# A change to a kernel

A Trainium2 kernel in raw Bass. Each change is traced through the code before it is run; then its result is given, and at the end why.

## The inputs

From the reference program:

~~~python
D_MODEL = 1024
BATCH = 1
SEQ = 512
DEPTH = 1
CHUNK = 64
D_MIX = D_MODEL
D_POOL = D_MIX // 2
D_LRU = D_MIX - D_POOL
POOL_WINDOWS = (2, 4, 8, 16)
POOL_GROUPS = len(POOL_WINDOWS)
POOL_GW = D_POOL // POOL_GROUPS
LRU_HEADS = 8
LRU_HD = D_LRU // LRU_HEADS
CONV_W = 4
LRU_C = 8.0
PEER_HEADS = 8
PEER_NKEYS = 128
PEER_N = PEER_NKEYS * PEER_NKEYS
PEER_DKEY = 256
PEER_TOPK = 16
PEER_BLOCK = 128
LN_EPS = 1e-5
ALPHA = (2.0 * DEPTH) ** 0.25
BETA = (8.0 * DEPTH) ** -0.25
kernel_name = "hybrid_pool_rglru_peer_deepnorm_adaln"
_drawn_inputs = setup_inputs
def setup_inputs(seed: int = 0) -> dict:
    key = jax.random.key(seed)
    ks = jax.random.split(key, 32)
    f32 = jnp.float32
    D = D_MODEL
    L = DEPTH
    def nrm(k, shape, s):
        return jax.random.normal(k, shape, f32) * s
    gate_slots = jnp.repeat(jnp.array([0.0, 0.0, 1.0, 0.0, 0.0, 1.0], f32), D)
    a_c = jax.random.uniform(ks[15], (L, D_LRU), f32, 0.9, 0.999)
    a0 = a_c ** (1.0 / LRU_C)
    return {
        "x": nrm(ks[0], (BATCH, SEQ, D), 1.0),
        "c": nrm(ks[1], (BATCH, D), 1.0),
        "ln0_g": 1.0 + nrm(ks[2], (D,), 0.02),
        "ln0_b": nrm(ks[3], (D,), 0.02),
        "ada_w": nrm(ks[4], (L, D, 6 * D), 0.2 * D ** -0.5),
        "ada_b": gate_slots + nrm(ks[5], (L, 6 * D), 0.02),
        "w_in": nrm(ks[6], (L, D, D_POOL + 2 * D_LRU), D ** -0.5),
        "pool_w": nrm(ks[7], (L, POOL_GROUPS, POOL_GW, POOL_GW), POOL_GW ** -0.5),
        "pool_scale": 1.0 + nrm(ks[8], (L, D_POOL), 0.02),
        "conv_w": nrm(ks[9], (L, CONV_W, 1, D_LRU), CONV_W ** -0.5),
        "conv_b": nrm(ks[10], (L, D_LRU), 0.02),
        "lru_wa": nrm(ks[11], (L, LRU_HEADS, LRU_HD, LRU_HD), LRU_HD ** -0.5),
        "lru_ba": nrm(ks[12], (L, LRU_HEADS, LRU_HD), 0.02),
        "lru_wx": nrm(ks[13], (L, LRU_HEADS, LRU_HD, LRU_HD), LRU_HD ** -0.5),
        "lru_bx": nrm(ks[14], (L, LRU_HEADS, LRU_HD), 0.02),
        "lru_lambda": jnp.log(a0) - jnp.log1p(-a0),
        "w_out": nrm(ks[16], (L, D_MIX, D), BETA * D_MIX ** -0.5),
        "ln1_g": 1.0 + nrm(ks[17], (L, D), 0.02),
        "ln1_b": nrm(ks[18], (L, D), 0.02),
        "peer_wq": nrm(ks[19], (L, D, PEER_HEADS * PEER_DKEY), D ** -0.5),
        "peer_k1": nrm(ks[20], (L, PEER_NKEYS, PEER_DKEY // 2), (PEER_DKEY // 2) ** -0.5),
        "peer_k2": nrm(ks[21], (L, PEER_NKEYS, PEER_DKEY // 2), (PEER_DKEY // 2) ** -0.5),
        "peer_u": nrm(ks[22], (L, PEER_N, D), D ** -0.5),
        "peer_v": nrm(ks[23], (L, PEER_N, D), BETA),
        "ln2_g": 1.0 + nrm(ks[24], (L, D), 0.02),
        "ln2_b": nrm(ks[25], (L, D), 0.02),
    }
def setup_inputs(seed=0):
    import zlib
    import numpy as np
    out = dict(_drawn_inputs(seed))
    spreads = {}
    factors = {'lru_ba': 19.445, 'lru_bx': 5.725, 'ln2_g': 8.167, 'ln2_b': 8.021, 'pool_scale': 2.791}
    for name, (base, spread) in spreads.items():
        noise = np.random.default_rng([zlib.crc32(name.encode()), seed]).standard_normal(out[name].shape)
        drawn = base * np.exp(spread * noise) if base else spread * noise
        out[name] = __import__('jax').numpy.asarray(drawn.astype(out[name].dtype))
    for name, factor in factors.items():
        out[name] = (out[name] * factor).astype(out[name].dtype)
    return out
~~~

## The kernel

This version passes the check below. Parts that the changes do not touch are left out, as marked.

~~~python
from contextlib import ExitStack
import concourse.bass as bass
from concourse import mybir
from concourse.alu_op_type import AluOpType as ALU
F32 = mybir.dt.float32
F32R = mybir.dt.float32r
F16 = mybir.dt.float16
U32 = mybir.dt.uint32
I32 = mybir.dt.int32
ACT = mybir.ActivationFunctionType
AX = mybir.AxisListType
P = 128
D = 1024
KD = D // P
S = 512
TB = S // P
DENSE = TB - 1
SD = DENSE * P
# ... lines 19 to 24 left out
DK = 256
NK = 128
# ... lines 27 to 35 left out
NSPLIT = len(BY_VECTOR)
MOD_UPPER = 64
# ... lines 38 to 40 left out
GATE_BANKS = {4: 6, 5: 5}
# ... lines 42 to 51 left out
GT = 2
# ... lines 53 to 57 left out
CLOSE = 2
# ... lines 59 to 64 left out
TOK = 2
PAIRS = 4
STEPS = DENSE * 2 * 4
BATCH = PAIRS * TOK
BUFS = 4
STAGE_T = 64
NST = SD // STAGE_T
# ... lines 72 to 94 left out
Z_BANKS = 4
Y_BANKS = 7
# ... lines 97 to 109 left out
C_ID, C_IOTA, C_ONE, C_MEAN, C_EPS, C_CNT = 0, P, 2 * P, 3 * P, 3 * P + 1, 3 * P + 2
NCONST = C_CNT + NG * PAD_P
class Chain:
    def __init__(self, eng, sem, reg=None, per=0):
        self.eng, self.sem, self.reg, self.per, self.n = eng, sem, reg, per, 0
    def link(self, ins):
        ins.then_inc(self.sem, 1)
        self.n += 1
        self.eng.wait_ge(self.sem, self.n if self.reg is None else self.reg * self.per + self.n)
def build(nc, x, cols, rows, consts, ada_w, w_in, w_out, wq, pool_w, wa, wx, k1t, k2t, ut, u, v, out):
    ctx = ExitStack()
    with ctx:
        def sb(name, shape, dt=F32):
            return ctx.enter_context(nc.sbuf_tensor(name, shape, dt))
        def sem(name):
            return ctx.enter_context(nc.semaphore(name))
        gates = nc.dram_tensor("gates_dram", [NT // 2, P, NST, 2 * STAGE_T], F32, kind="Internal").ap()
        x_dram = nc.dram_tensor("x_between_dram", [TB, P, D], F32, kind="Internal").ap()
        early = nc.dram_tensor("early_dram", [T_EARLY, P, SD], F32, kind="Internal").ap()
        bank = [ctx.enter_context(nc.psum_tensor(f"bank{i}", [P, 512], F32)) for i in range(8)]
# ... lines 130 to 141 left out
        h_hi = sb("h_hi", [P, KD, S], F32R)
        pick_at = sb("pick_at", [P, PICKS], I32)
        pick_w, dots, pick_g = (sb(n, [P, PICKS]) for n in ("pick_w", "dots", "pick_g"))
        before = ExitStack()
# ... lines 146 to 148 left out
        xt = before.enter_context(nc.sbuf_tensor("xt", [P, TB, D], F32))
# ... lines 150 to 159 left out
        w_hi = sb("w_hi", [P, 2, 2, SD], F32R)
# ... lines 161 to 164 left out
        h_lo = sb("h_lo", [P, KD, S], F32R)
        sb("gap3", [P, 2048])
        h_nat = sb("h_nat", [P, D])
        picked = sb("picked", [P, D])
        w_raw = sb("w_raw", [P, 2 * GT, SD])
        st_last = sc[:, 0:24].rearrange("p (n s) -> p n s", n=4)
        GELU_AT = 21504
        gelu_out = arena[:, GELU_AT:GELU_AT + GT * SD].rearrange("p (g n) -> p g n", g=GT)
        ident = cst[:, C_ID:C_ID + P]
# ... lines 174 to 187 left out
        def carve(spec):
            at, got = 0, []
            for shape in spec:
# ... lines 191 to 193 left out
                a = arena[:, at:at + n]
# ... lines 195 to 199 left out
                at += n
            assert at <= ARENA, at
# ... lines 202 to 229 left out
        wT = tail[:, key_words + BUFS * hot_words:key_words + BUFS * hot_words + S]
        iT, wThl = (arena[:, a:a + S].bitcast(F16).rearrange("p (b n t) -> p b n t", n=2, t=BATCH)
                    for a in (ARENA - 2 * S, ARENA - S))
        late_ada = tuple(a.rearrange("p t d -> p (t d)").rearrange("p (k n) -> p k n", k=KD) for a in (xt, quad))
        i1T, i2T, wTh, wTl = iT[:, :, 0], iT[:, :, 1], wThl[:, :, 0], wThl[:, :, 1]
# ... lines 235 to 238 left out
        def last_v(j):
            return tuple(t[:, 4 * j:4 * j + 4, :].rearrange("p (m k) n -> p m (k n)", m=2) for t in (h_hi, h_lo))
        def last_w(j):
            return tuple(t.rearrange("p g k e -> p (g k e)")[:, 2 * j * SD:2 * (j + 1) * SD]
                         .rearrange("p (m n) -> p m n", m=2) for t in (u_hi, u_lo))
        s_x = [sem(f"x_landed{n}") for n in range(TB)]
        s_piece = [sem(f"piece_landed{n}") for n in range(SLOTS)]
        s_u = [sem(f"u_landed{n}") for n in range(RT)]
        s_v = [sem(f"v_pair_landed{n}") for n in range(2)]
        s_g = [sem(f"gate_pair_landed{n}") for n in range(2)]
        s_early = [sem(f"early_landed{n}") for n in range(2)]
        s_spill = [sem(f"early_stored{n}") for n in range(GT)]
        s_cst, s_col, s_rows, s_gatew, s_keys, s_out = (
            sem(n) for n in ("cst_landed", "col_landed", "rows_landed", "gatew_landed", "keys_landed",
                             "out_stored"))
        s_stage = [sem(f"stage_stored{n}") for n in range(2)]
        s_last = [sem(f"last_gates_stored{n}") for n in range(PARTS)]
        s_grow = sem("late_gate_block_summed")
        s_late = [sem(f"late_ada_landed{n}") for n in range(2)]
        s_tap = sem("last_tap_ready")
        (s_zero, s_silu, s_modmm, s_sc, s_aggr, s_sd, s_ln, s_tr, s_hfull_v, s_hfull_a, s_zmm, s_zev, s_poolmm, s_pooly,
         s_poolev, s_conv, s_gmm, s_sig, s_absl, s_expl, s_decay, s_a, s_th, s_bsq, s_sqrt,
         s_lru, s_part, s_gatein, s_rowg, s_ymm, s_yres, s_x0mul, s_x0) = (
            sem(n) for n in (
                "pads_zeroed", "silu_made", "mod_summed", "scales_ready", "stats_ready", "sd_ready",
                "normalised", "transposed", "h_full_by_vector", "h_full_by_scalar", "z_summed", "z_ready", "pool_summed", "pool_input_ready",
                "pool_ready", "conv_ready", "gate_summed", "gate_ready", "abs_lambda_ready", "exp_lambda_ready",
                "decay_ready", "a_ready", "tanh_ready", "b_square_ready", "b_root_ready",
                "lru_ready", "mod_part_ready", "gate_bias_landed", "gate_rows_ready", "y_summed", "y_read",
                "residual_scaled", "residual_ready"))
        (s_hmean, s_centre, s_qmm, s_qev, s_smm, s_sev, s_routed, s_e1e2, s_qsd,
         s_shift, s_exp, s_wt, s_hot, s_scmm, s_scev) = (
            sem(n) for n in (
                "head_mean_ready", "wq_centred", "q_summed", "q_ready", "scores_summed", "scores_ready",
                "scores_ranked", "experts_ready",
                "q_sd_ready", "values_shifted", "exp_ready", "weights_ready",
                "onehots_ready", "scatter_bank_full", "scatter_bank_read"))
        s_hhi, s_hlo, s_uhi, s_ulo, s_vhi, s_vlo, s_whi, s_wlo, s_keyof = (
            sem(n) for n in ("h_hi_ready", "h_lo_ready", "u_hi_ready", "u_lo_ready", "v_hi_ready", "v_lo_ready",
                             "weighted_hi_ready", "weighted_lo_ready", "key_table_ready"))
        s_amm, s_act, s_w, s_vmm, s_acc, s_zacc, s_fsd, s_frs = (
            sem(n) for n in ("expert_summed", "expert_gelu", "expert_weighted", "value_summed", "value_added",
                             "picked_zeroed", "final_sd_ready", "final_times_gain"))
        s_fin = [sem(f"output{n}_ready") for n in range(TB)]
        s_sqsum = sem("query_squares_summed")
# ... lines 284 to 289 stand in the diff
        s_nmean, s_ln0 = sem("mean_times_rstd"), sem("first_normalised")
        s_xs, s_xb, s_xl = sem("residual_stored"), sem("residual_back"), sem("last_residual_back")
        s_rows_of = [sem(f"picked_rows_landed{n}") for n in range(NBUF)]
        s_pick, s_used, s_hnmm, s_hnat, s_dotg, s_pickg = (
            sem(n) for n in ("picks_ready", "picked_rows_used", "natural_h_summed", "natural_h_ready", "dots_gelu",
                             "picks_weighted"))
        s_evict = sem("closing_bank_read")
        s_rstd, s_timesr = sem("final_rstd_ready"), sem("final_times_rstd")
        s_last_picked = sem("picked_sum_gated")
        s_scaled, s_resid = sem("residual_block_times_alpha"), sem("residual_half_added")
        s_cv, s_cl, s_cs, s_cg, s_cf, s_ff = (sem(n) for n in ("vector_step", "route_step", "softmax_step",
                                                         "late_gate_step", "final_step", "final_stats"))
        src = {"ada": ada_w, "win": w_in, "wout": w_out, "wq": wq}
        at_piece = {p: n for n, p in enumerate(PIECES)}
        win_order = [j for name, j in PIECES if name == "win"]
        def piece(name, j):
            return piece_buf[:, SLOT_OF[at_piece[(name, j)]]]
        def wait_piece(eng, name, j):
            n = at_piece[(name, j)]
            eng.wait_ge(s_piece[SLOT_OF[n]], 16 * SLOT_OF[:n + 1].count(SLOT_OF[n]))
        def used_up(n):
            name, j = PIECES[n]
            if name == "ada":
                return (s_modmm if j < NSPLIT else s_part), j + 1
            if name == "win":
                return s_wtlo, 4 * (win_order.index(j) + 1)
            if name == "wout":
                return s_ymm, 2 * TB
            return s_centre, 2 * (j + 1)
        def split_of(n):
# ... lines 320 to 324 left out
        def weights(n):
# ... lines 326 to 328 left out
            at = (h % 2) * DK + half * P
            return piece("wq", h // 2)[:, :, at:at + P]
        def tokens_of(stage_of):
            return (slice(0, TB * P), slice(0, SD), slice(SD, TB * P))[stage_of]
        def input_bank(stage_of, k):
            if stage_of == 2:
                return bank[BANKS_LAST[k]][:, k // 2 % 2 * P:(k // 2 % 2 + 1) * P]
            if stage_of == 1:
                return bank[BANKS_DENSE[k]][:, 0:SD]
# ... lines 338 to 347 left out
        def _(sp):
# ... lines 349 to 394 left out
            def store_part(half, n):
                store_gates(half // 2, half % 2, STORE_PARTS[n], s_last[n] if half == NST - 1 else s_stage[half % 2])
# ... lines 397 to 416 left out
            for n in range(T_SCATTER):
                load_u(0, T_RANK + n)
                half, nth = divmod(n + 1, PARTS)
                if nth == 0:
                    sp.wait_ge(s_scev, 4 + half * STAGE_T // 4)
# ... lines 422 to 424 left out
                if n == T_SCATTER - 2:
                    sp.wait_ge(s_stage[0], 16 * (PARTS * DENSE + 1))
# ... lines 427 to 436 left out
            sp.wait_ge(s_part, 11)
# ... lines 438 to 445 left out
            sp.wait_ge(s_scmm, 4 + SD // 4)
# ... lines 447 to 479 left out
        def _(pool):
# ... lines 481 to 489 left out
            def affine(n):
# ... lines 491 to 497 left out
                else:
                    pool.wait_ge(s_x0mul, n - 2 * TB + 1)
                    pool.tensor_tensor(x_of, x_of, row_b[:, cols_of], ALU.add).then_inc(s_x0, 1)
            def lo_weights(n):
                hi, lo = split_of(n)
                pool.wait_ge(s_wthi, n + 1)
                pool.tensor_tensor(lo, weights(n), hi.bitcast(F32), ALU.subtract).then_inc(s_wtlo, 1)
# ... lines 505 to 515 left out
            def centre(h):
                pool.wait_ge(s_hmean, h + 1)
                w = piece("wq", h // 2)[:, :, (h % 2) * DK:(h % 2 + 1) * DK]
                pool.tensor_tensor(w, w, hmean[:, h, :].unsqueeze(2).to_broadcast([P, KD, DK]), ALU.add
# ... lines 520 to 528 left out
            def sum_squares(h):
                pool.wait_ge(s_qev, 2 * h + 2)
                pool.tensor_tensor(sq[:, h % 2, 0], sq[:, h % 2, 0], sq[:, h % 2, 1], ALU.add).then_inc(s_sqsum, 1)
            for h in range(1, H):
                if h == 4:
                    pool.wait_ge(s_centre, 4)
                if h >= 4:
                    centre(h)
                if h > 1:
                    lo_weights(NZ + 2 * h)
                lo_weights(NZ + 2 * h + 1)
                sum_squares(h - 1)
            def split_u(i, c):
                pool.wait_ge(s_uhi, i * RT + (c + 1))
                for ks, done in ((slice(0, KD // 2), s_ulo_part), (slice(KD // 2, KD), s_ulo)):
                    pool.tensor_tensor(u_lo[:, c % GT, ks], u_raw[:, c % RT, ks], u_hi[:, c % GT, ks].bitcast(F32),
                                       ALU.subtract).then_inc(done, 1)
            split_u(0, 0)
            split_u(0, 1)
            sum_squares(H - 1)
            pool.wait_ge(s_wtlo, NZ + 2 * H)
            for n in range(4 * TB):
                split_u(0, GT + n)
                affine(n)
            with pool.Fori(4 * TB // RT, T_RANK // RT - 1) as i:
                for s in range(RT):
                    split_u(i, GT + s)
            for n in range(T_RANK - RT, T_RANK - 2):
                if GT + n == T_TURN:
                    pool.wait_ge(s_pick, 1)
# ... lines 559 to 564 stand in the diff
                    pool.wait_ge(s_used, n - NBUF + 1)
                pool.indirect_dma_start(row_buf(n), None, of, bass.IndirectOffsetOnAxis(ap=pick_at[:, k:k + 1], axis=0)
                                        ).then_inc(s_rows_of[n % NBUF], 16)
            v_rows = v.rearrange("t p d -> (t p) d")
            pool.wait_ge(s_pick, 1)
            pool.wait_ge(s_stage[0], 16 * (PARTS * DENSE + 1))
            pool.wait_ge(s_w, 1)
            for n in range(2):
                fetch(n)
            pool.wait_ge(s_part, 12)
            for n in range(2, 2 * PICKS):
                fetch(n)
            for o in range(OUTS):
                tb, cols_of = o // 2, slice(o % 2 * DH, (o % 2 + 1) * DH)
                pool.wait_ge(s_scaled, tb + 1)
                pool.wait_ge(s_evict, o + 1)
                pool.tensor_tensor(x_back[:, tb, cols_of], x_back[:, tb, cols_of], quad[:, tb, cols_of], ALU.add
                                   ).then_inc(s_resid, 1)
            pool.wait_ge(s_rows, 96)
            for tb in range(DENSE - 1):
                pool.wait_ge(s_timesr, tb + 1)
                pool.tensor_tensor(x_back[:, tb, :], x_back[:, tb, :], row_b[:, :], ALU.add).then_inc(s_fin[tb], 1)
        @block.scalar
        def _(act):
            act.dma_start(col[:, :], cols).then_inc(s_col, 16)
            act.dma_start(cst[:, :], consts).then_inc(s_cst, 16)
            act.wait_ge(s_col, 16)
            act.activation(silu_c, vec("c"), ACT.Silu).then_inc(s_silu, 1)
            act.wait_ge(s_absl, 1)
            act.activation(t4[2], t4[0], ACT.Exp, scale=-1.0).then_inc(s_expl, 1)
            def root_of_variance(nth, tb):
                act.wait_ge(s_aggr, TB * nth + tb + 1)
                act.activation(sd[:, tb:tb + 1], mv[:, tb, 1:2], ACT.Sqrt, bias=eps).then_inc(s_sd, 1)
            def modulate(stage_of, scale, bias, chunks=range(KD)):
                base, tokens = KD * stage_of, tokens_of(stage_of)
                act.wait_ge(s_sc, 2 if stage_of else 1)
                for k in chunks:
# ... lines 602 to 605 left out
                    act.activation(h_hi[:, k, tokens], made, ACT.Identity,
# ... lines 607 to 731 left out
            def early_gelu(i, c, banks):
# ... lines 733 to 736 left out
                act.activation(gelu_out[:, c % GT, :], bank[banks[c % GT]][:, 0:SD], ACT.Gelu_apprx_tanh
# ... lines 738 to 759 left out
            for n, (dst, scale) in enumerate(((i1T, 1.0), (i2T, 1.0), (wT[:, 0:2 * P], GATE_UP),
                                              (wT[:, 2 * P:SD], GATE_UP))):
                act.wait_ge(s_scmm, n + 1)
                src_at = (slice(0, SD), slice(0, SD), slice(0, 2 * P), slice(2 * P, SD))[n]
                made = bank[n][:, src_at]
                if n < 2:
                    made = made.rearrange("p (b t) -> p b t", t=BATCH)
                act.activation(dst[:, 0:SD // BATCH] if n < 2 else dst, made, ACT.Copy, scale=scale).then_inc(s_scev, 1)
# ... lines 768 to 770 left out
            for step in range(STEPS):
                b = step // 4 % 2
                if step % 4 == 0:
                    act.wait_ge(s_stage[b], 16 * (PARTS * (step // 8) + 1))
                for q in range(4):
                    act.wait_ge(s_scmm, 4 + step * 4 + q + 1)
                    at = step % 4 * 16 + 4 * q
                    dst = stage[b][:, :, at:at + 4].rearrange("p i t -> p t i")
                    act.activation(dst, bank[q][:, :].rearrange("p (t i) -> p t i", t=4), ACT.Copy,
                                   scale=1.0 / GATE_UP).then_inc(s_scev, 1)
                early_gelu(0, T_RANK + step, BANKS_SCATTER)
# ... lines 782 to 788 left out
            def late_gelu(i, c):
# ... lines 790 to 792 left out
                act.activation(w_raw[:, c % 2 * 2 + 1, :], bank[BANKS_SCATTER[c % 2]][:, 0:SD], ACT.Gelu_apprx_tanh
# ... lines 794 to 804 left out
            for n in range(T_STORE):
                early_gelu(0, T_RANK + T_SCATTER + n, BANKS_SCATTER)
                if n == AT_NATURAL + 1:
                    act.wait_ge(s_part, 11)
                    for half in range(2):
                        act.wait_ge(s_hnmm, half + 1)
                        act.activation(h_nat[:, half * DH:(half + 1) * DH], bank[2 + half][:, :], ACT.Copy).then_inc(s_hnat, 1)
# ... lines 812 to 849 left out
        def _(pe):
            def modulation(j):
                pe.wait_ge(s_part, j + 1)
                if j in GATE_PIECES:
                    mm = pe.matmul(bank[GATE_BANKS[j]][:, :], ones, part[:, j % 2, :], start=True, stop=True)
                else:
                    at = 4 * j + (MOD_UPPER if j < NSPLIT else 0)
                    for m in range(4):
                        mm = pe.matmul(bank[7][:, at + m:at + m + 1], part[:, j % 2, m * P:(m + 1) * P],
                                       ones[:, 0:1], start=True, stop=True)
                mm.then_inc(s_modmm, 1)
# ... lines 861 to 869 left out
            def transposes(chunks):
                pe.wait_ge(s_ln0, TB)
                for k in chunks:
                    if k >= len(BANKS_X):
                        pe.wait_ge(s_hlo, k - len(BANKS_X) + 1)
                    for tb in range(TB):
                        mm = pe.transpose(input_bank(0, k)[:, tb * P:(tb + 1) * P],
                                          xt[:, tb, k * P:(k + 1) * P], ident)
                    mm.then_inc(s_tr, 1)
# ... lines 879 to 896 left out
            def z_chunk(n, k):
                w_hi_of, w_lo_of = split_of(n)
                mm = thrice(bank[n % Z_BANKS][:, :], k, KD, ((w_hi_of[:, k, :], w_lo_of[:, k, :]),
                                                             (h_hi[:, k, :], h_lo[:, k, :])))
                if k == KD - 1:
                    mm.then_inc(s_zmm, 1)
# ... lines 903 to 949 left out
            def mixer_output(n, chunks):
# ... lines 951 to 955 left out
                for k in chunks:
# ... lines 957 to 961 left out
                    mm = pe.matmul(bank[n % Y_BANKS][:, :], y_of[:, (n // 2) * P:(n // 2 + 1) * P],
                                   piece("wout", n % 2)[:, k, :], start=(k == 0), stop=(k == KD - 1))
                if KD - 1 in chunks:
                    mm.then_inc(s_ymm, 1)
# ... lines 966 to 978 left out
            def dense_transposes(chunks):
                for k in chunks:
# ... lines 981 to 984 left out
                    for tb in range(DENSE):
                        mm = pe.transpose(input_bank(1, k)[:, tb * P:(tb + 1) * P], xt[:, tb, k * P:(k + 1) * P], ident)
                    mm.then_inc(s_tr, 1)
            def last_transposes():
                for k in range(KD):
                    pe.wait_ge(s_ln, TB if k < KD // 2 else TB + 1)
                    mm = pe.transpose(input_bank(2, k), xt[:, TB - 1, k * P:(k + 1) * P], ident)
                    if k % 4 == 3:
                        mm.then_inc(s_tr, 1)
# ... lines 994 to 999 left out
            def query_chunk(h, half, k, tokens=slice(0, TB * P)):
                w_hi_of, w_lo_of = split_of(NZ + 2 * h + half)
                return thrice(bank[query_bank(h, half)][:, tokens], k, KD, ((w_hi_of[:, k, :], w_lo_of[:, k, :]),
                                                                            (h_hi[:, k, tokens], h_lo[:, k, tokens])))
# ... lines 1004 to 1012 left out
            for half in range(2):
                for k in range(KD):
                    if half == 0:
                        pe.wait_ge(s_hlo, 2 * KD + k + 1)
                    mm = query_chunk(0, half, k, tokens_of(2))
                mm.then_inc(s_qmm, 1)
            pe.wait_ge(s_yres, 2 * TB)
            def queries(h):
                for half in range(2):
# ... lines 1022 to 1024 left out
                    for k in range(KD):
                        mm = query_chunk(h, half, k)
                    mm.then_inc(s_qmm, 1)
            def scores(par, h, first, var_at):
# ... lines 1029 to 1031 left out
                for tb in range(TB):
                    for half in range(2):
                        at = (tb % 2) * DK + half * NK
                        pe.matmul(bank[(2, 5)[par] + tb // 2][:, at:at + NK],
                                  qT[:, par, half, tb * P:(tb + 1) * P], keys[:, half, :], start=True, stop=True)
                pe.wait_ge(s_sqsum, h + 1)
                for tb in range(TB):
                    mm = pe.matmul(bank[4][:, var_at(tb)], sq[:, par, 0, tb * P:(tb + 1) * P], mean_col,
                                   start=True, stop=True)
                mm.then_inc(s_smm, 1)
# ... lines 1042 to 1055 left out
            def expert_inputs(i, c, b, free, chunks=range(KD)):
# ... lines 1057 to 1061 left out
                for k in chunks:
                    if in_parts and k == KD // 2:
                        pe.wait_ge(s_ulo, i * RT + (c + 1))
                    mm = thrice(bank[b][:, 0:SD], k, KD, ((u_hi[:, c % GT, k, :], u_lo[:, c % GT, k, :]),
                                                          (h_hi[:, k, 0:SD], h_lo[:, k, 0:SD])))
                if KD - 1 in chunks:
                    mm.then_inc(s_amm, 1)
# ... lines 1069 to 1080 left out
            pe.wait_ge(s_wt, 1)
            pe.wait_ge(s_e1e2, H)
            for n, (m, blocks) in enumerate(((e1, range(DENSE)), (e2, range(DENSE)), (wt, range(2)),
                                             (wt, range(2, DENSE)))):
                if n == 1:
                    pe.wait_ge(s_act, T_TURN - 1)
                for tb in blocks:
                    mm = pe.transpose(bank[n][:, tb * P:(tb + 1) * P], m[:, tb, :], ident)
                mm.then_inc(s_scmm, 1)
            def scatter(step):
                for q in range(4):
                    n, b = step * 2 + q // 2, (step * 2 + q // 2) % BUFS
                    pe.wait_ge(s_hot, n + 1)
                    pe.wait_ge(s_scev, step * 4 + q + 1)
                    for t in range(4):
                        pair, at = divmod(4 * (q % 2) + t, TOK)
                        pe.matmul(bank[q][:, t * P:(t + 1) * P], onehot[b][:, 1, pair, :, at],
                                  gate[b][:, 0, pair, :, at], start=True, stop=False)
                        mm = pe.matmul(bank[q][:, t * P:(t + 1) * P], onehot[b][:, 1, pair, :, at],
                                       gate[b][:, 1, pair, :, at], start=False, stop=True)
                    mm.then_inc(s_scmm, 1)
            expert_inputs(0, T_TURN - 1, BANKS_RANK[(T_TURN - 1) % GT], None, range(AT_TURN, KD))
            for c in range(T_TURN, T_RANK):
                expert_inputs(0, c, BANKS_SCATTER[c % GT], c - (GT - 1))
            for step in range(STEPS):
                scatter(step)
                c = T_RANK + step
                expert_inputs(0, c, BANKS_SCATTER[c % GT], c - (GT - 1))
            for c in range(T_RANK + T_SCATTER, T_EARLY):
# ... lines 1110 to 1119 stand in the diff
                pe.wait_ge(s_part, 11 + g // 4)
                pe.wait_ge(s_act, T_EARLY + g + 3)
                pe.matmul(bank[BANKS_SCATTER[g % 2]][:, SD:], ones, part[:, g // 4, g % 4 * P:(g % 4 + 1) * P],
                          start=True, stop=True).then_inc(s_grow, 1)
            def values(w_of, v_of, t, half, first, last, cols_of=slice(0, DH), to=None):
                (wh, wl), (vh, vl) = w_of, v_of
                t, d = slice(t * P, (t + 1) * P), slice(half * DH + cols_of.start, half * DH + cols_of.stop)
                o = 2 * (t.start // P) + half
                return thrice(bank[o if to is None else to][:, 0:cols_of.stop - cols_of.start], 0 if first else 1, 2 if last else 3, ((wh[:, t], wl[:, t]), (vh[:, d], vl[:, d])))
            def pair_of(q, j):
                return tuple(of[:, q, j, 0:SD] for of in (w_hi, w_lo)), tuple(of[:, q, j, :] for of in (v_hi, v_lo))
            def pair(i, c):
                expert_inputs(i, T_EARLY + c + 1, BANKS_SCATTER[(c + 1) % 2], i * RT + (T_EARLY + c))
                pe.wait_ge(s_wlo, i * PER + (c + 1))
                pe.wait_ge(s_vlo, i * PER + (c + 1))
                for t in range(DENSE):
                    for half in range(2):
                        for j in range(2):
                            w_of, v_of = pair_of(c % 2, j)
                            mm = values(w_of, v_of, t, half, isinstance(i, int) and i + c + j == 0, False)
                mm.then_inc(s_vmm, 1)
            expert_inputs(0, T_EARLY, BANKS_SCATTER[0], T_EARLY - 1)
            pe.wait_ge(s_hnat, 2)
            for n in range(GATE_ROWS * PER):
                if 3 <= n < 11:
                    pe.wait_ge(s_rowg, 2 + n - 2)
                pair(n // PER, n % PER)
                if 1 <= n < 9:
                    late_gate_block(n - 1)
# ... lines 1149 to 1155 left out
            for o in range(OUTS):
                for q in range(CLOSE):
                    for j in range(2):
                        w_of, v_of = pair_of(q, j)
                        mm = values(w_of, v_of, o // 2, o % 2, False, q + j == CLOSE)
                mm.then_inc(s_vmm, 1)
            pe.wait_ge(s_wlo, NGROUP)
            pe.wait_ge(s_vlo, NGROUP)
            for o in range(OUTS):
# ... lines 1165 to 1167 left out
                for cols_of, to in LAST_BANKS if o == OUTS - 1 else ((slice(0, DH), o),):
                    for q in range(CLOSE):
                        (wh, wl), (vh, vl) = last_w(q), last_v(q)
                        for j in range(2):
                            mm = values((wh[:, j], wl[:, j]), (vh[:, j], vl[:, j]), o // 2, o % 2, q + j == 0,
                                        q + j == CLOSE, cols_of, to)
                    mm.then_inc(s_vmm, 1)
        @block.vector
        def _(ve):
# ... lines 1177 to 1189 left out
            def normalise(nth, tb):
# ... lines 1191 to 1193 left out
                ve.tensor_scalar(xt[:, tb, :], xt[:, tb, :], mv[:, tb, 0:1], rstd[:, tb:tb + 1],
                                 ALU.subtract, ALU.mult).then_inc(s_ln, 1)
            def partial_modulation(j, chunks=range(KD)):
# ... lines 1197 to 1207 left out
                for k in chunks:
# ... lines 1209 to 1214 left out
                    last = ve.scalar_tensor_tensor(out=part[:, j % 2, :], in0=src_of[:, k, :],
                                                   scalar=silu_c[:, k:k + 1], in1=part[:, j % 2, :],
                                                   op0=ALU.mult, op1=ALU.add)
                    if k < end - 1:
                        link(last)
                if end - 1 in chunks:
                    last.then_inc(s_part, 1)
            def add_gate_row():
                ve.wait_ge(s_gatein, 16)
                for b in range(2):
# ... lines 1225 to 1227 left out
                    ve.tensor_tensor(part_row, part_row, bank[GATE_BANKS[j]][:, :], ALU.add).then_inc(s_rowg, 1)
            def read_mod(a, b, pieces, mod):
                ve.wait_ge(s_modmm, pieces)
                o = COLS["ada_b"][0]
                link(ve.tensor_tensor(mod[:, a:b], bank[7][:, a:b], col[:, o + a:o + b], ALU.add))
            def scales(shift, scale, g, b, out_scale, out_bias, mod):
                ve.scalar_tensor_tensor(out=out_scale, in0=mod[:, scale:scale + 8], scalar=1.0, in1=vec(g),
                                        op0=ALU.add, op1=ALU.mult)
                link(ve.scalar_tensor_tensor(out=out_bias, in0=mod[:, scale:scale + 8], scalar=1.0, in1=vec(b),
                                             op0=ALU.add, op1=ALU.mult))
                ve.tensor_tensor(out_bias, out_bias, mod[:, shift:shift + 8], ALU.add).then_inc(s_sc, 1)
            def low_input(stage_of, scale, bias, chunks=range(KD)):
                base, tokens = KD * stage_of, tokens_of(stage_of)
                ve.wait_ge(s_sc, 2 if stage_of else 1)
                for k in chunks:
                    full = h_full[:, k % 4, tokens]
                    ve.wait_ge(s_hhi, base + k + 1)
                    if k % 2 == 0:
                        if base + k >= 4:
                            ve.wait_ge(s_hlo, base + k - 3)
                        ve.tensor_scalar(full, input_bank(stage_of, k), scale[:, k:k + 1],
                                         bias[:, k:k + 1], ALU.mult, ALU.add).then_inc(s_hfull_v, 1)
# ... lines 1250 to 1252 left out
                    ve.tensor_tensor(h_lo[:, k, tokens], full, h_hi[:, k, tokens].bitcast(F32), ALU.subtract
                                     ).then_inc(s_hlo, 1)
            def low_weights_of(n):
                hi, lo = split_of(n)
                ve.wait_ge(s_wthi, n + 1)
                ve.tensor_tensor(lo, weights(n), hi.bitcast(F32), ALU.subtract).then_inc(s_wtlo, 1)
# ... lines 1259 to 1263 left out
            def decay_terms(nth):
                if nth == 0:
                    ve.wait_ge(s_expl, 1)
                    link(ve.tensor_scalar(z, e, 2.0, None, ALU.add))
# ... lines 1268 to 1272 left out
                for n in range(17, 1, -2):
                    link(ve.scalar_tensor_tensor(out=p, in0=p, scalar=1.0 / n, in1=z2, op0=ALU.add, op1=ALU.mult))
                link(ve.scalar_tensor_tensor(out=p, in0=p, scalar=1.0, in1=z, op0=ALU.add, op1=ALU.mult))
                link(ve.scalar_tensor_tensor(out=p, in0=p, scalar=2.0, in1=m, op0=ALU.mult, op1=ALU.add))
# ... lines 1277 to 1288 left out
            link(ve.tensor_tensor(mod[:, 0:16], mod[:, 0:16], bank[7][:, MOD_UPPER:MOD_UPPER + 16], ALU.add))
# ... lines 1290 to 1295 left out
            def convolve(channels):
                for t in range(CONV_W - 1):
                    for c in channels:
# ... lines 1299 to 1302 left out
                        last = ve.scalar_tensor_tensor(out=xc[:, c, :], in0=shifted, scalar=vec("conv_w", 4 * t + c),
                                                       in1=xc[:, c, :], op0=ALU.mult, op1=ALU.add)
# ... lines 1305 to 1330 left out
            for c in range(4):
                ve.wait_ge(s_th, c + 1)
                ve.scalar_tensor_tensor(out=gi[:, c, :], in0=gi[:, c, :], scalar=1.0, in1=gr[:, c, :],
                                        op0=ALU.add, op1=ALU.mult).then_inc(s_bsq, 1)
            ve.wait_ge(s_zev, 8)
            bufs = (zp, pa, pb, pa, pb)
            def window_sums(n):
                a, b, w = bufs[n], bufs[n + 1], WINDOWS[n]
                link(ve.tensor_tensor(b[:, n:, PAD_P:], a[:, n:, PAD_P:], a[:, n:, PAD_P - w // 2:PAD_P - w // 2 + S],
                                      ALU.add))
# ... lines 1341 to 1347 left out
            for c in range(4):
                last = ve.tensor_tensor_scan(gr[:, c, :], decayed[:, c, :], gi[:, c, :], 0.0, ALU.mult, ALU.add)
# ... lines 1350 to 1357 left out
            for g, w in enumerate(WINDOWS):
                b = bufs[g + 1][:, g, PAD_P:]
                last = ve.scalar_tensor_tensor(out=b, in0=b, scalar=1.0 / w, in1=zp[:, g, PAD_P:],
                                               op0=ALU.mult, op1=ALU.subtract)
            link(last)
            for g in range(NG):
                ve.tensor_tensor(bufs[g + 1][:, g, PAD_P:2 * PAD_P], ramp[:, g, :], zp[:, g, PAD_P:2 * PAD_P],
                                 ALU.subtract).then_inc(s_pooly, 1)
# ... lines 1366 to 1369 left out
            def affine(tb):
# ... lines 1371 to 1374 left out
                ve.tensor_tensor(xt[:, tb, :], xt[:, tb, :], row_b[:, :], ALU.add).then_inc(s_x0, 1)
            affine(0)
            affine(1)
            def head_mean(h):
                wait_piece(ve, "wq", h // 2)
                w = piece("wq", h // 2)[:, :, h % 2 * DK:(h % 2 + 1) * DK]
                link(ve.tensor_reduce(hsum[:, h, :], w, AX.X, ALU.add))
                ve.tensor_scalar(hmean[:, h, :], hsum[:, h, :], -1.0 / DK, None, ALU.mult).then_inc(s_hmean, 1)
            def last_residual(half):
# ... lines 1384 to 1391 left out
                link(ve.scalar_tensor_tensor(out=piece_x, in0=piece_x, scalar=ALPHA,
                                             in1=y_gated[:, n % 4, :], op0=ALU.mult, op1=ALU.add))
                link(ve.bn_stats(st[:, tb, half, :], piece_x))
            def last_normalise():
# ... lines 1396 to 1400 left out
                for half in range(2):
                    piece_x = xt[:, tb, half * 512:(half + 1) * 512]
                    ve.tensor_scalar(piece_x, piece_x, mv[:, tb, 0:1], rstd[:, tb:tb + 1],
                                     ALU.subtract, ALU.mult).then_inc(s_ln, 1)
            def residual(tb):
# ... lines 1406 to 1412 left out
                for half in range(2):
                    piece_x = xt[:, tb, half * 512:(half + 1) * 512]
                    last = ve.scalar_tensor_tensor(out=piece_x, in0=piece_x, scalar=ALPHA,
                                                   in1=y_gated[:, (2 * tb + half) % 4, :], op0=ALU.mult, op1=ALU.add)
# ... lines 1417 to 1438 left out
            def top_k(parts, step, done=None):
                for val, idx, data in parts:
                    last = ve.max(val[:, 0:8], data)
                step(last)
# ... lines 1443 to 1446 left out
                step(last)
                for val, idx, data in parts:
                    last = ve.max(val[:, 8:16], data)
                step(last)
# ... lines 1451 to 1463 left out
            step = Chain(ve, s_cl).link
            def route(h):
                chosen, pos, quarter, low, numbers = tables_of(TABLE_BANKS[h])
                ve.wait_ge(s_sev, h * 2 + 2)
                if TABLE_BANKS[h] not in (None,) + TABLE_BANKS[:h]:
                    ve.wait_ge(s_qev, 2 * H - 1 if h else 4)
                    step(ve.tensor_copy(numbers, iota[:, 0:K]))
                last = top_k([(s_val[:, half, tb, :], pos[:, half, tb, :].bitcast(U32),
                               s_of[h][:, tb, half * NK:(half + 1) * NK])
                              for tb in range(TB) for half in range(2)], step)
                last.then_inc(s_routed, 1)
                ve.wait_ge(s_routed, h + 1)
                ve.tensor_tensor(cand[:, :, 0:CAND_A].rearrange("p t (a b) -> p t a b", a=4),
                                 s_val[:, 0, :, 0:4].unsqueeze(3).to_broadcast([P, TB, 4, K]),
                                 s_val[:, 1, :, :].unsqueeze(2).to_broadcast([P, TB, 4, K]), ALU.add)
                step(ve.tensor_tensor(cand[:, :, CAND_A:].rearrange("p t (a b) -> p t a b", a=K - 4),
                                      s_val[:, 0, :, 4:].unsqueeze(3).to_broadcast([P, TB, K - 4, 4]),
                                      s_val[:, 1, :, 0:4].unsqueeze(2).to_broadcast([P, TB, K - 4, 4]), ALU.add))
                step(top_k([(vs[:, tb, h * K:(h + 1) * K], chosen[:, tb, :].bitcast(U32), cand[:, tb, :])
                            for tb in range(TB)], step))
# ... lines 1484 to 1489 left out
                step(ve.tensor_scalar(dci[3], ci, 3, None, ALU.bitwise_and))
                ve.scalar_tensor_tensor(out=ka, in0=dci[0], scalar=-12.0, in1=dci[1], op0=ALU.add, op1=ALU.max)
                step(ve.scalar_tensor_tensor(out=low, in0=ci, scalar=float(CAND_A), in1=dci[2],
                                             op0=ALU.is_lt, op1=ALU.mult))
                step(ve.tensor_tensor(kb, low, dci[3], ALU.add))
                ve.tensor_tensor(eq_b, kb.unsqueeze(2).to_broadcast([P, TB * K, K]), iota16, ALU.is_equal)
                step(ve.tensor_tensor(eq_a, ka.unsqueeze(2).to_broadcast([P, TB * K, K]), iota16, ALU.is_equal))
                ea = eq_a.rearrange("p (t j) a -> p t j a", t=TB)
                eb = eq_b.rearrange("p (t j) a -> p t j a", t=TB)
                ve.tensor_tensor(ea, ea, pos[:, 0].bitcast(U32).unsqueeze(2).to_broadcast([P, TB, K, K]), ALU.mult)
                step(ve.tensor_tensor(eb, eb, pos[:, 1].bitcast(U32).unsqueeze(2).to_broadcast([P, TB, K, K]), ALU.mult))
                ve.tensor_reduce(e1[:, :, h * K:(h + 1) * K], ea, AX.X, ALU.add)
                ve.tensor_reduce(e2[:, :, h * K:(h + 1) * K], eb, AX.X, ALU.add).then_inc(s_e1e2, 1)
            for h in range(3, H):
                head_mean(h)
            for h in range(H):
                route(h)
            link = Chain(ve, s_cs).link
            ve.wait_ge(s_qsd, 1)
            link(ve.reciprocal(pk[:, 1, :], pk[:, 0, :]))
            v4 = vs.rearrange("p t (h k) -> p t h k", h=H)
            w4 = wt.rearrange("p t (h k) -> p t h k", h=H)
            full = [P, TB, H, K]
            link(ve.tensor_tensor(v4, v4, pk[:, 1, :].rearrange("p (h t) -> p t h", h=H).unsqueeze(3).to_broadcast(full),
                                  ALU.mult))
            ve.tensor_tensor(w4, v4, v4[:, :, :, 0:1].to_broadcast(full), ALU.subtract).then_inc(s_shift, 1)
            ve.tensor_copy(key_of, iota.unsqueeze(2).to_broadcast([P, P, TOK]))
            ve.wait_ge(s_exp, 1)
            link(ve.tensor_reduce(pk[:, 2, :].rearrange("p (t h) -> p t h", t=TB), v4, AX.X, ALU.add))
            link(ve.reciprocal(pk[:, 3, :], pk[:, 2, :]))
            ve.tensor_tensor(w4, v4, pk[:, 3, :].rearrange("p (t h) -> p t h", t=TB).unsqueeze(3).to_broadcast(full),
                             ALU.mult).then_inc(s_wt, 1)
            ve.wait_ge(s_e1e2, H)
            link(ve.scalar_tensor_tensor(out=dots[:, :], in0=e1[:, XB, :], scalar=float(NK), in1=e2[:, XB, :],
                                         op0=ALU.mult, op1=ALU.add))
# ... lines 1525 to 1539 stand in the diff
                ve.tensor_tensor(u_lo[:, c % GT], u_raw[:, c % RT], u_hi[:, c % GT].bitcast(F32), ALU.subtract
                                 ).then_inc(s_ulo, 1)
            def index_onehots(m):
                if m >= BUFS:
# ... lines 1544 to 1562 stand in the diff
                split_u(0, split)
                split += 1
            def weigh(c):
                ve.wait_ge(s_early[c % 2], 16 * (c // 2 + 1))
                ve.wait_ge(s_g[c % 2], 16 * (c // 2 + 1))
                ve.wait_ge(s_act, T_EARLY + c + 1)
                made = w_raw[:, c % 2 * 2:c % 2 * 2 + 2, :].rearrange("p j (b t) -> p j b t", b=NST)
                ve.tensor_tensor(made, made, gate_in[:, c % 2].rearrange("p b j t -> p j b t"), ALU.mult).then_inc(s_w, 1)
            def lo_v(c):
                ve.wait_ge(s_vhi, c + 1)
                if c < 2:
                    ve.wait_ge(s_last[2 + c], 16)
                ve.tensor_tensor(v_lo[:, c % 2], v_raw[:, c % 2 * 2:c % 2 * 2 + 2, :], v_hi[:, c % 2].bitcast(F32),
                                 ALU.subtract).then_inc(s_vlo, 1)
            def lo_w(c):
                ve.wait_ge(s_whi, c + 1)
                ve.tensor_tensor(w_lo[:, c % 2, :, 0:SD], w_raw[:, c % 2 * 2:c % 2 * 2 + 2, :], w_hi[:, c % 2].bitcast(F32),
                                 ALU.subtract).then_inc(s_wlo, 1)
            done = [0]
            def picks(count):
                for n in range(done[0], done[0] + count):
                    k, rows_of = n % PICKS, row_buf(n)
                    ve.wait_ge(s_rows_of[n % NBUF], 16 * (n // NBUF + 1))
                    if n == 0:
                        ve.wait_ge(s_hnat, 2)
                    if n < PICKS:
                        ve.scalar_tensor_tensor(out=rows_of, in0=rows_of, scalar=1.0, in1=h_nat[:, :], op0=ALU.mult,
                                                op1=ALU.mult, accum_out=dots[:, k:k + 1]).then_inc(s_used, 1)
                        continue
                    if n == PICKS:
# ... lines 1593 to 1596 left out
                    ve.scalar_tensor_tensor(out=picked[:, :], in0=rows_of, scalar=pick_g[:, k:k + 1], in1=picked[:, :],
                                            op0=ALU.mult, op1=ALU.add).then_inc(s_used, 1)
                done[0] += count
            def add_late_gate_block(g):
# ... lines 1601 to 1603 left out
                ve.tensor_tensor(part_row, part_row, bank[BANKS_SCATTER[g % 2]][:, SD:], ALU.add).then_inc(s_rowg, 1)
# ... lines 1605 to 1624 left out
            ve.wait_ge(s_scmm, 4 + SD // 4)
            link = Chain(ve, s_cg).link
            early_end = T_EARLY + 2
            for c in range(split, early_end):
# ... lines 1629 to 1632 left out
                if n == 1:
                    partial_modulation(10, range(KD // 2, KD))
                    ve.wait_ge(s_part, 11)
# ... lines 1636 to 1658 left out
            def final_times_gain(x_of, tb, nth):
                ve.wait_ge(s_ff, nth + 1)
                ve.scalar_tensor_tensor(out=x_of, in0=x_of, scalar=mv[:, tb, 0:1], in1=row_g[:, :],
                                        op0=ALU.subtract, op1=ALU.mult).then_inc(s_frs, 1)
            def final_output(x_of, tb, nth):
# ... lines 1664 to 1666 left out
                for part_of in FIN_PARTS[tb]:
                    ve.scalar_tensor_tensor(out=x_of[:, part_of], in0=x_of[:, part_of],
                                            scalar=rstd[:, tb:tb + 1], in1=row_b[:, part_of], op0=ALU.mult, op1=ALU.add
# ... lines 1670 to 1675 left out
            for j in range(CLOSE):
                hi, lo = last_v(j)
                ve.wait_ge(s_vhi, NGROUP - CLOSE + j + 1)
                ve.tensor_tensor(lo, v_raw[:, 2 * j:2 * j + 2, :], hi.bitcast(F32), ALU.subtract).then_inc(s_vlo, 1)
            for j in range(CLOSE):
                hi, lo = last_w(j)
                ve.wait_ge(s_whi, NGROUP - CLOSE + j + 1)
                ve.tensor_tensor(lo, w_raw[:, 2 * j:2 * j + 2, :], hi.bitcast(F32), ALU.subtract).then_inc(s_wlo, 1)
# ... lines 1684 to 1690 left out
            link(ve.scalar_tensor_tensor(out=x_last, in0=x_last, scalar=ALPHA, in1=picked[:, :], op0=ALU.mult, op1=ALU.add))
# ... lines 1692 to 1702 left out
            for tb in range(DENSE):
                last_block = tb == DENSE - 1
                stats = st_last if last_block else st[:, tb, :, :]
                for half in range(2):
                    o = 2 * tb + half
                    ve.wait_ge(s_resid, o + 1)
                    for n, (part_of, b) in enumerate(LAST_BANKS if o == OUTS - 1 else ((slice(0, DH), o),)):
                        piece_x = x_back[:, tb, half * DH + part_of.start:half * DH + part_of.stop]
                        ve.wait_ge(s_vmm, PER * LOOPS + OUTS + o + 1 + n)
                        link(ve.tensor_tensor(piece_x, piece_x, bank[b][:, 0:part_of.stop - part_of.start], ALU.add))
# ... lines 1713 to 1771 left out
~~~

## The check

Each version is built for the chip and then run in the instruction-level simulator with its race detector on. The run must end, and the outputs must be finite and agree with the reference within bounds. A version can fail by a data race, a semaphore race, a deadlock, NaN or inf, wrong values, a read of memory that it has not written, or a refusal by the build. The simulator fills memory that was never written with NaN and refuses most reads of bytes that still belong to an earlier tile.

## Change 1, to the kernel above

~~~diff
--- before.py
+++ after.py
@@ -284,6 +284,7 @@
         s_wthi, s_wtlo = sem("weights_hi_ready"), sem("weights_lo_ready")
         s_onehot = sem("index_onehots_ready")
         s_first = sem("first_weights_landed")
+        s_hwhole = sem("whole_input_of_the_last_block")
         s_ulo_part = sem("first_chunks_of_low_input")
         s_half = [sem(f"first_half_of_piece_{j}_landed") for j in range(NSPLIT)]
         s_vg = sem("last_values_gated")
@@ -559,6 +560,8 @@
                 split_u(0, GT + n)
             pool.wait_ge(s_x0, 3 * TB)
             load_rows("ln2_g", "ln2_b")
+            pool.tensor_tensor(h_nat[:, :].rearrange("p (k t) -> p k t", k=KD), h_hi[:, :, SD:].bitcast(F32),
+                               h_lo[:, :, SD:].bitcast(F32), ALU.add).then_inc(s_hwhole, 1)
             def fetch(n):
                 of, k = (u, v_rows)[n // PICKS], n % PICKS
                 if n >= NBUF:
@@ -1110,10 +1113,10 @@
                 expert_inputs(0, c, BANKS_SCATTER[c % GT], c - (GT - 1))
                 if c == T_RANK + T_SCATTER + AT_NATURAL:
                     pe.wait_ge(s_scev, 4 + SD // 4)
+                    pe.wait_ge(s_hwhole, 1)
                     for k in range(KD):
                         at = bank[2 + k // 4][:, k % 4 * P:(k % 4 + 1) * P]
-                        pe.matmul(at, h_hi[:, k, SD:].bitcast(F32), ident, start=True, stop=False)
-                        mm = pe.matmul(at, h_lo[:, k, SD:].bitcast(F32), ident, start=False, stop=True)
+                        mm = pe.matmul(at, h_nat[:, k * P:(k + 1) * P], ident, start=True, stop=True)
                         if k % 4 == 3:
                             mm.then_inc(s_hnmm, 1)
             def late_gate_block(g):
@@ -1525,15 +1528,6 @@
             ve.wait_ge(s_wt, 1)
             ve.tensor_copy(pick_w[:, :], wt[:, XB, :])
             ve.tensor_copy(pick_at[:, :], dots[:, :]).then_inc(s_pick, 1)
-            ve.wait_ge(s_scev, 4)
-            for b in range(2):
-                ve.sem_inc(s_stage[b], 16)
-            wT_b = wT[:, 0:SD].rearrange("p (b t) -> p b t", t=BATCH)
-            high, low_of = (a[:, 0:SD // BATCH] for a in (wTh, wTl))
-            ve.tensor_copy(high, wT_b).then_inc(s_keyof, 1)
-            ve.wait_ge(s_keyof, 1)
-            ve.tensor_tensor(low_of, wT_b, high, ALU.subtract).then_inc(s_keyof, 1)
-            ve.wait_ge(s_keyof, 2)
             both = [P, 2, PAIRS, P, TOK]
             def split_u(i, c):
                 ve.wait_ge(s_uhi, i * RT + (c + 1))
@@ -1544,19 +1538,28 @@
                     ve.wait_ge(s_scmm, 4 + 2 * (m - BUFS + 1))
                 ve.tensor_tensor(onehot[m % BUFS], key_of.unsqueeze(1).unsqueeze(1).to_broadcast(both),
                                  of_batch(iT, m), ALU.is_equal).then_inc(s_onehot, 1)
+            ve.wait_ge(s_scev, 2)
+            index_onehots(0)
+            index_onehots(1)
+            ve.wait_ge(s_scev, 4)
+            for b in range(2):
+                ve.sem_inc(s_stage[b], 16)
+            wT_b = wT[:, 0:SD].rearrange("p (b t) -> p b t", t=BATCH)
+            high, low_of = (a[:, 0:SD // BATCH] for a in (wTh, wTl))
+            ve.tensor_copy(high, wT_b).then_inc(s_keyof, 1)
+            ve.wait_ge(s_keyof, 1)
+            ve.tensor_tensor(low_of, wT_b, high, ALU.subtract).then_inc(s_keyof, 1)
+            ve.wait_ge(s_keyof, 2)
             def gate_onehots(m):
                 ve.wait_ge(s_onehot, m + 1)
                 ve.tensor_tensor(gate[m % BUFS], onehot[m % BUFS][:, 0:1].to_broadcast(both),
                                  of_batch(wThl, m), ALU.mult).then_inc(s_hot, 1)
             split = T_RANK
             for step in range(STEPS):
-                index_onehots(2 * step)
-                if step == 0:
-                    gate_onehots(0)
-                    index_onehots(1)
-                else:
+                if step:
+                    index_onehots(2 * step)
                     index_onehots(2 * step + 1)
-                    gate_onehots(2 * step)
+                gate_onehots(2 * step)
                 gate_onehots(2 * step + 1)
                 if step == 0:
                     ve.wait_ge(s_ulo, split)
~~~

### Trace

1. The hunks, in order.
 - Hunk 1 adds semaphore `s_hwhole`.
 - Hunk 2 adds a GpSimd `tensor_tensor` after `load_rows("ln2_g", "ln2_b")`. It writes `h_nat` [128, 1024], viewed as (k t) with k=8, t=128, from `h_hi[:, :, SD:]` and `h_lo[:, :, SD:]`, and increments `s_hwhole` by 1.
 - Hunk 3 makes TensorE wait `s_hwhole >= 1` and replaces two accumulating identity matmuls per k by one, with `h_nat[:, k*P:(k+1)*P]` as stationary operand, into banks 2 and 3.
 - Hunk 4 removes the block from `ve.wait_ge(s_scev, 4)` to `ve.wait_ge(s_keyof, 2)` on VectorE.
 - Hunk 5 puts it back after `index_onehots(0)` and `index_onehots(1)`, which are guarded by `ve.wait_ge(s_scev, 2)`, and makes the loop skip the index calls at step 0.

2. Shapes and legality of the new add. S=512, SD=384, so `h_hi[:, :, SD:]` is [128, 8, 128]. The output view is [128, 8, 128]. All three operands are SBUF, 4-byte and start at partition 0. GpSimd reads no PSUM here. The output is F32, so no float32r rounding question arises on it. The same engine already reads `.bitcast(F32)` views of F32R tensors in `lo_weights`. Legal.

3. The matmul. `pe.matmul(at, h_nat[...], ident, start=True, stop=True)` computes h_nat_k.T @ ident, so tokens land on partitions and 128 features on columns, as each of the two removed products did. Bank 2 receives k=0..3 at columns 0..511, bank 3 receives k=4..7. Each group has one matmul and disjoint columns, so the clearing of `has_written` bits over the bank by a later start clears no data; the PSUM page of the Trainium skill says only bits are cleared. The operands are F32, as the bitcast ones were. The value is (hi+lo) rounded once in fp32 by GpSimd instead of added in PSUM, which is the same sum to rounding.

4. Who else uses `h_nat`? Its first printed user was the ScalarE evacuation, `act.activation(h_nat[:, half * DH:(half + 1) * DH], bank[2 + half][:, :], ACT.Copy).then_inc(s_hnat, 1)`. It now overwrites the matmul's own stationary data. Half 0 waits `s_hnmm >= 1`, fired by the k=3 matmul. It writes `h_nat[:, 0:512]` (DH is D/2, since two halves cover D and a bank is 512 wide). The matmuls k=0..3 read columns 0..511 exactly, and matmuls complete in program order, so all four are done at the increment. The matmuls k=4..7 read columns 512..1023, disjoint from that write. Half 1 waits `s_hnmm >= 2`, after k=7. The write after read is ordered on both halves.

5. Is the memory of `h_nat` still in use by something earlier when GpSimd writes it? The old first write came at `AT_NATURAL + 1` in the store stage; the new one comes after `pool.wait_ge(s_x0, 3 * TB)`. The tensor sits in the second layout, after `before` closes, so its bytes may lie over `xt`, piece buffers, or others in the left-out lines 146 to 161. `h_nat` is declared behind `h_lo` and an explicit `sb("gap3", [P, 2048])`. So the question is which `before` tensor lies under it, and whether that tensor is finished at the new point.

6. Candidates underneath include `xt` [128, 4, 1024], 16 KiB, and whatever follows it. The line `late_ada = tuple(... for a in (xt, quad))` shows that `xt` is used late: its bytes receive ada pieces during the closing stages. The wait `pool.wait_ge(s_x0, 3 * TB)` says the last affine on `x_of` is done; `s_x0` counts 4 for the first norm and 8 halves after. `row_b` and its gain are then free, which is what `load_rows` needs. Uses of `xt` after that, such as the store to `x_dram` (`s_xs`), are reads by DMA and are not covered by `s_x0`.

7. The layout of `h_nat` against that: `u_hi`, `u_lo`, `u_raw` and `w_hi` come into the region before `h_lo`. `h_lo` is itself declared in the second layout yet written during the first norm by `low_input`, so the region from `h_lo` onward cannot overlay a `before` tensor live at that time. The `gap3` placed next is padding that steps over a still-used tensor. `h_nat`, `picked` and `w_raw` follow. The next tensors' first printed writes are late: `w_raw` under late_gelu, `picked` at the second half of the picks. The bytes under `h_nat` were thus probably first-stage storage, such as piece slots, q data or routing tables; the lines that would name it are left out.

8. When does the new add run? GpSimd executes it after `split_u(0, GT + n)` for n up to T_RANK-3, whose tail passes `pool.wait_ge(s_pick, 1)` when `GT + n == T_TURN`. That wait is inside the loop `range(T_RANK - RT, T_RANK - 2)` if T_TURN lies between T_RANK-RT+GT and T_RANK-1. TensorE uses T_TURN with `for c in range(T_TURN, T_RANK)` as the last of the rank-stage chunks, so the wait should be met there. `s_pick` is incremented by `tensor_copy(pick_at...)`, after all of `route`, after the softmax and after `s_wt`. VectorE's own earlier instructions on routing tables have then been issued in queue order, with chains on `s_cl` and `s_cs`.

9. So at the add, the query, score, route and softmax work is over, and `wq` pieces are consumed, as the queries precede routing. What may still be live: `e1`, `e2` and `wt`, read by the transposes into banks 0..3 that wait `s_wt` and `s_e1e2`; and the scatter tables, `arena` and `tail`. If `h_nat` overlaid `e1`, `e2` or `wt`, the add would race with those transposes. The lines that place those names are left out. `dots`, `pick_w` and `pick_at` are declared outside `before`, and `e1[:, XB]` is read before `s_pick`. The add follows `s_pick` but not `s_scmm >= 4`. This stays the open place; no printed line makes `e1` or `wt` alias `h_nat`, and both tables live with `arena`-carved storage (`carve`), separate from `h_nat`.

10. Are the inputs complete? `h_hi[:, :, SD:]` and `h_lo[:, :, SD:]` are the last block of the input, written by `modulate(2)` and `low_input(2)`, the latter waiting `s_hhi`. TensorE waits `s_hlo, 2 * KD + k + 1` in `query_chunk(0, ...)`, before any scores. `s_pick` follows the scores through `s_sev`, so both are ordered before the add. Later writers of those columns are `last_v`, which views `h_hi`/`h_lo` whole, for the closing values; these come after expert_inputs end, behind `s_hnmm` in TensorE order and `s_hwhole`.

11. Deadlock by `s_hwhole`? GpSimd reaches the add after `s_x0 >= 12`, long satisfied, and `split_u`, which waits `s_uhi` from ScalarE. TensorE waits for it only at `c == T_RANK + T_SCATTER + AT_NATURAL`, after the scatter. GpSimd's next waits come after the add, so nothing blocks it. Another effect is delay: `fetch(0)` starts behind the add, harmless.

12. VectorE reorder. `index_onehots(0)` now waits only `s_scev >= 2`. It reads `iT` through `of_batch(iT, m)`, filled by ScalarE's n=0 and n=1 Copies, i1T and i2T, which raise `s_scev` to 1 and 2. ScalarE's increments come on completion. `key_of` was written by `tensor_copy(key_of, ...)` on VectorE, with `s_exp` and chain links in between. Writes go to `onehot[0]` and `onehot[1]`, `BUFS` = 4.

13. What could the `onehot` buffers overlay before `s_scev >= 4`? They sit in `tail` at `key_words + BUFS * hot_words`-style offsets, with `wT` behind the hot areas, so `wT` is disjoint from them. The stage between 2 and 4 is the transposes of `wt` (n=2, 3) read by TensorE, and ScalarE's write of `wT`. If `tail` overlays `wt`, the early one-hot writes would overwrite `wt` before TensorE's n=3 transpose reads it. `s_scev >= 2` implies only that transposes n=0,1 are complete, so `e1` and `e2` are free but `wt` is not. `iT` and `wThl` lie at ARENA-1024 and ARENA-512, so their Copies precede any wait on n=2 and n=3 and `wt` cannot be there safely either. The carve lines that place `wt` and the definition of `tail` are left out; the change picks exactly 2, the count at which e1, e2 are read.

14. Loop: step 0 runs gate_onehots(0) and (1), later steps index(2s), index(2s+1), gate(2s), gate(2s+1). Step 2: index(4) waits `s_scmm >= 4 + 2*(1)` = 6, the scatter of pair 0; index(5) waits 8. TensorE needs `s_hot` 1 and 2 from step 0, already issued. At step 2 the old order also issued both index calls first, so no new cycle. `s_onehot` counts m+1 in order. `wTh`/`wTl` are ready by `s_keyof >= 2` before gate_onehots(0). The two `sem_inc(s_stage[b], 16)` still follow `s_scev >= 4`.

15. Weighing: the printed orderings close, deadlock and values included. The riskiest access is the early write of `onehot[0..1]` against `wt`'s last transposes, with the early `h_nat` write next. For `h_nat` the closing line is `pool.wait_ge(s_pick, 1)`, and for the inputs `s_hlo` under `query_chunk`. The placement of `tail` against `wt` is in unprinted lines. The forecast is a pass, with a data race the main alternative.

Verdict before the run: it passes the check (chance of passing: 69 in 100).

### Result

The version failed with a data race.

~~~text
RaceCondition: Single-core race (core 0)
WRITE(xt) without proper synchronization with prior op WRITE(h_nat) which is Pool instruction #143, but this WRITE is only synchronized with Pool instructions through #140. The current op is SDMA packets on HWDGE queue of SP (qSPDynamicHW) engines 0,1,2,3,4,5,6,7,8,9,10,11,12,13,14,15 (#105 on engine 0).
Prior Instruction I-806 :  PL TensorTensor out=[dt.float32@h_nat_set:[[1024, 128], [1, 1024]]] in=[dt.float32@h_hi_set+384:[[4096, 128], [512, 8], [1, 128]], dt.float32@h_lo_set+384:[[4096, 128], [512, 8], [1, 128]]] op=AluOpType.add  update:S[whole_input_of_the_last_block]++1
Current Instruction I-245 :  SP DMACopy wait:S[residual_stored]>=16 out=[dt.float32@xt_set:[[4096, 128], [1, 4096]]] in=[dt.float32@ada_w_dram_set+5242880:[[4096, 128], [1, 4096]]] queue=qSPDynamicHW mode=Copy oob_is_err=True cce_op=AluOpType.bypass single_packet=False ant_dge_precooked=True  update:S[late_ada_landed0]+=16
~~~

## Trying a fix

Pool instruction #143, the new add into `h_nat`, races with the SP DMA into `xt`, which is covered only through Pool #140 and waits `residual_stored` >= 16. So `h_nat` lies over bytes of `xt`. The DMA's source offset 5242880 is 10 x 524288, ada piece 10; its semaphore `late_ada_landed0` belongs to `late_ada[0]`, the view of `xt`. VectorE still reads that piece until the second half of `partial_modulation(10, ...)` raises `s_part` to 11. ScalarE's old first write of `h_nat` stood behind `act.wait_ge(s_part, 11)`; the add precedes any such wait. The repair must put the add after that reader. Holding the DMA back for `s_hwhole` instead would let it destroy the sum, so the wait belongs on GpSimd.

~~~diff
--- before.py
+++ after.py
@@ -561,4 +561,5 @@
             pool.wait_ge(s_x0, 3 * TB)
             load_rows("ln2_g", "ln2_b")
+            pool.wait_ge(s_part, 11)
             pool.tensor_tensor(h_nat[:, :].rearrange("p (k t) -> p k t", k=KD), h_hi[:, :, SD:].bitcast(F32),
                                h_lo[:, :, SD:].bitcast(F32), ALU.add).then_inc(s_hwhole, 1)
~~~

With `s_part` at 11, piece 10 has landed and been read, so the add follows both. The new risk is a cycle: TensorE waits for `s_hwhole`, which now waits for VectorE at `n == 1` of its closing splits. Those likely need only chunks that TensorE finished before the wait. GpSimd's next fetch waits `s_w` anyway. A race hidden by the first, in the early one-hots, remains possible because the placement of `tail` is left out. Chance of passing: 77 in 100.

The patched version passed the check.

The run confirms that the add behind `pool.wait_ge(s_part, 11)` is ordered with the load and that no cycle results; it was not run on a chip. The patch cures the fault and keeps both the single matmul and the early one-hots, a reorder that no run tested alone. It gives up running the add before piece 10 is summed. The forecast's remarks on chunks and `tail` guessed at left-out lines.

## Why change 1 failed

The rule is from the code and the message: a sum that is still to be read once the load of piece 10 may start can be written into the bytes that the piece borrows only after VectorE has read the piece. ScalarE's wait protected them before, but holds only its own queue.

A chip could be harmed too (not run). The overview page of the Trainium skill says engines are ordered only by semaphores, so the load can overwrite the summed block, or the add corrupt the piece before it is read.

The trace in hindsight. Step 4 quoted `act.activation(h_nat[:, half * DH:(half + 1) * DH], bank[2 + half][:, :], ACT.Copy)` and examined its order with the matmuls, but skipped the wait that stands before its loop, `act.wait_ge(s_part, 11)`. Nothing that the copy reads needs `s_part`, so the wait had to protect the destination.

Step 6 even saw that `late_ada` puts ada pieces into `xt`, then turned to reads by the residual store and dropped the incoming load. Step 7 settled on "probably first-stage storage" for the bytes under `h_nat`, an assumption. Its conclusion that the region from `h_lo` onward cannot overlay a `before` tensor live at the first norm is false: the message puts `h_nat` over `xt`, which `transposes` reads during that norm. Nor did it consider a later reload of `xt`. Step 15 took `pool.wait_ge(s_pick, 1)` as the closing line, yet `s_pick` says nothing of piece 10. The list in step 9 of what may still be live leaves that piece out as well.

The suspicion in steps 13 and 15, `onehot` against `wt`, is no fault the check finds: the patched version keeps that reorder and passes. Step 13 is also wrong that Copies before the wait on n=2 fill `wThl`: VectorE writes its two halves, by `ve.tensor_copy(high, wT_b)` and the subtraction after it, behind `ve.wait_ge(s_scev, 4)`.

To carry over. When a buffer's first write moves to another engine or earlier, list every wait that stood before the old first write. Each one that the old write's sources do not explain may guard the bytes written: find the use that it guards, and order the new write with that use.
